# A change to a kernel

A Trainium2 kernel in raw Bass. Each change is traced through the code before it is run; then its result is given, and at the end why.

## The inputs

From the reference program:

~~~python
D_MODEL = 1024
BATCH = 1
SEQ = 512
DEPTH = 1
DA_HEADS = 8
DA_DH = 64
DA_QK = DA_HEADS * 2 * DA_DH
DA_V = DA_HEADS * 2 * DA_DH
DA_QBLOCK = 128
ROPE_THETA = 10000.0
GDN_HEADS = 8
GDN_DK = 128
GDN_DV = 128
GDN_QK = GDN_HEADS * GDN_DK
GDN_VW = GDN_HEADS * GDN_DV
GDN_CONV_DIM = 2 * GDN_QK + GDN_VW
CONV_K = 5
GDN_CHUNK = 64
N_EXPERTS = 16
EXPERT_FF = 2048
CAP_FACTOR = 2
NORM_EPS = 1e-6
IN_WIDTH = 2 * DA_QK + DA_V + GDN_CONV_DIM + GDN_VW + 4 * GDN_HEADS + 2 * D_MODEL
CHUNK = 64
Q_BLOCK = 128
A_HEADS = 4
A_HEAD_DIM = 128
A_WIDTH = A_HEADS * A_HEAD_DIM
A_KV_RANK = 128
IDX_HEADS = 8
IDX_DIM = 64
TOPK_MAX = 256
B_HEADS = 4
B_KEY_DIM = 128
B_VAL_DIM = 128
B_WIDTH = B_HEADS * B_VAL_DIM
B_FORGET = B_HEADS * B_KEY_DIM
D_MIX = A_WIDTH + B_WIDTH
REL_BUCKETS = 32
REL_MAX_DIST = 256
DEEPNORM_ALPHA = (2.0 * DEPTH) ** 0.25
DEEPNORM_BETA = (8.0 * DEPTH) ** -0.25
LN_EPS = 1e-5
RMS_EPS = 1e-6
D_IN_PROJ = int(sum(n for _, n in _SPLITS))
def setup_inputs(seed=0):
    out = dict(first_inputs(seed))
    for name, value in second_inputs(seed + 1).items():
        if name != "x":
            out[name + "_2"] = value
    return out
def setup_inputs(seed=0):
    import zlib
    import numpy as np
    out = dict(_drawn_inputs(seed))
    spreads = {}
    factors = {'gdn_norm_w': 5.323,
     'lambda_q1': 5.717,
     'lambda_k1': 8.0,
     'subln_w': 4.576,
     'norm2_w': 4.173,
     'norm_f_w': 2.734,
     'w_uk_2': 3.175,
     'kv_norm_g_2': 8.0,
     'rel_bias_2': 8.0,
     'lb_logits_2': 4.594,
     'hgrn_norm_g_2': 5.81,
     'ln_b_2': 2.87}
    for name, (base, spread) in spreads.items():
        noise = np.random.default_rng([zlib.crc32(name.encode()), seed]).standard_normal(out[name].shape)
        drawn = base * np.exp(spread * noise) if base else spread * noise
        out[name] = __import__('jax').numpy.asarray(drawn.astype(out[name].dtype))
    for name, factor in factors.items():
        out[name] = (out[name] * factor).astype(out[name].dtype)
    return out
~~~

## The kernel

This version passes the check below. Parts that the changes do not touch are left out, as marked.

~~~python
import math
from contextlib import ExitStack
import numpy as np
import concourse.bass as bass
from concourse import mybir
F32 = mybir.dt.float32
ALU = mybir.AluOpType
ACT = mybir.ActivationFunctionType
AX = mybir.AxisListType.X
P = 128
S = 512
NT = S // P
D = 1024
KD = D // P
HEADS = 8
# ... lines 16 to 69 left out
class Chain:
    def __init__(self, eng, own, counts):
        self.eng, self.own, self.counts = eng, own, counts
    def __call__(self, ins, sem=None, last=True):
# ... lines 74 to 77 left out
        if last:
            self.eng.wait_ge(sem, self.counts[key])
def build(nc, io):
    ctx = ExitStack()
    counts = {}
    with ctx:
        def sb(name, cols):
            return ctx.enter_context(nc.sbuf_tensor(name, [P, cols], F32))
# ... lines 86 to 99 left out
        up = [tab[:, T_UP + n * P:T_UP + (n + 1) * P] for n in range(NL)]
        iota = tab[:, T_IOTA:T_IOTA + CAP]
        X = sb("X", NT * D)
# ... lines 103 to 154 left out
        def load_slab(eng, slot, src, cols):
            k = src.shape[0] // P
            dst = SLB[slot][:, 0:k * cols].rearrange("p (k n) -> p k n", k=k)
            eng.dma_start(dst, src.rearrange("(k p) n -> p k n", p=P)).then_inc(slab_in[slot], 16)
            slab_n[slot] += 16
            return slab_in[slot], slab_n[slot]
        def slab(slot, k=KD, cols=512):
            return SLB[slot][:, 0:k * cols].rearrange("p (k n) -> p k n", k=k)
# ... lines 163 to 184 left out
        LO, HI, KLO, KHI = slice(0, H2), slice(H2, S), slice(0, K2), slice(K2, KD)
# ... lines 186 to 190 left out
        def left_of(src, s1, s2, s3, s4):
            return {M1: src[:, KLO, LO], M2: src[:, KHI, LO], M3: s4, M4: src[:, KHI, HI], M5: s1, M6: s2, M7: s3}
# ... lines 193 to 206 left out
        with nc.Block() as block:
            @block.sync
            def _(sp):
                def tile(t):
                    sp.dma_start(x3[:, t, :], io["x"][0, t * P:(t + 1) * P, :]).then_inc(tile_in[t], 16)
                def weights(i):
                    g = SLABS1[i]
                    src = w_in[:, g * 512:(g + 1) * 512]
                    if i:
                        load_slab(sp, i % 4, src, 512)
                        return
                    src = src.rearrange("(k p) n -> p k n", p=P)
                    sp.dma_start(slab(0)[:, 0:4, :], src[:, 0:4, :]).then_inc(first_half, 16)
                    tile(1)
                    sp.dma_start(slab(0)[:, 4:8, :], src[:, 4:8, :]).then_inc(slab_in[0], 16)
# ... lines 222 to 233 left out
                for name, n in (("norm1_w", 8), ("norm2_w", 8), ("subln_w", 1), ("gdn_norm_w", 1),
                                ("lb_logits_2", 8), ("hgrn_norm_g_2", 4)):
                    src = io[name]
                    src = src.rearrange("l (k p) -> (l k) p", p=P)
                    sp.dma_start(rows[at_row:at_row + n, P:2 * P], src).then_inc(rows_in, 16)
# ... lines 239 to 268 left out
            def _(pe):
# ... lines 270 to 298 left out
                def product(i, p):
# ... lines 300 to 308 left out
                    elif p == M6:
                        pe.wait_ge(st_sum, 2)
                        pe.wait_ge(st_t, 4 * i + 2)
                    elif p == M2:
                        pe.wait_ge(st_act, 2 * i + 1)
                    elif p == M7:
# ... lines 315 to 317 left out
                    elif p == M5:
                        pe.wait_ge(st_act, 2 * i + 2)
                    elif p == M4:
# ... lines 321 to 325 left out
                    for g in range(2):
                        cols = slice(g * P, (g + 1) * P)
                        for k in range(K2):
                            lhs, rhs = (w[:, k, cols], x_[:, k, :]) if i < NST - 1 else (x_[:, k, cols], w[:, k, :])
# ... lines 330 to 340 left out
            def _(act):
                a = A()
                nc.scalar.preload_act_table_set("natural_log_exp_and_others")
                def tile(t):
# ... lines 345 to 348 left out
                    rsqrt(a, stat[:, 8 + t:9 + t], stat[:, t:t + 1], 1.0 / D, tile_rstd)
# ... lines 350 to 477 left out
            def _(pe):
                def scores(n):
# ... lines 480 to 482 left out
                    elif n:
# ... lines 484 to 487 left out
                    for m_ in range(2):
                        rows_ = slice(64 * m_, 64 * m_ + 64)
# ... lines 490 to 640 left out
        inv = {n: sem("w_" + n) for n in ("gram", "kd", "src", "cols", "diff", "exp", "fac", "rows", "kk", "kt")}
        NC3 = 3 * HEADS
        SEQ = [u for i in range(HEADS) for u in (HEADS + i, i, 2 * HEADS + i)]
        POS = {u: p for p, u in enumerate(SEQ)}
# ... lines 645 to 660 left out
        grow = nc.dram_tensor("grow", [P, P], F32, kind="Internal").ap()
        Q32 = [slice(32 * b, 32 * b + 32) for b in range(4)]
# ... lines 663 to 666 left out
        EXTRA = [(kind, j) for kind, order in (("attn", range(KD)), ("gate", range(KD)), ("z", (0, 1, 2, 3, 5, 6, 4, 7))) for j in order]
        cut = [wab_[:, i * P:(i + 1) * P] for i in range(2)]
# ... lines 669 to 671 left out
        with nc.Block() as block:
            @block.gpsimd
            def _(pool):
# ... lines 675 to 683 left out
                for d, own, other in ((0, left, right_), (1, right_, left)):
                    g(gp.tensor_scalar(of_d(own, d), of_d(beta, d), 1.0, None, ALU.mult))
                    g(gp.memset(of_d(other, d), 1.0), inv["src"] if d else None)
# ... lines 687 to 690 left out
                pool.wait_ge(inv["cols"], 2)
# ... lines 692 to 699 left out
            def _(sp):
# ... lines 701 to 714 left out
                for i in range(HEADS):
                    matrix_rows(i)
                    if i == 3:
                        sp.wait_ge(inv["cols"], 2)
                        sp.dma_start(grow, trow).then_inc(inv["rows"], 16)
            @block.tensor
            def _(pe):
# ... lines 722 to 739 left out
                def sums(u):
# ... lines 741 to 745 left out
                    if n == 5:
                        pe.wait_ge(inv["cols"], 2)
                    pe.matmul(PS[4 + n % 2][:, :], ones, sq[n % 2], start=True, stop=True).then_inc(ss3, 1)
                def turn(u):
                    n = AT[u]
                    if u in NTH:
                        pe.wait_ge(qk_norm, NTH[u] + 1)
                        src = gk[:, u - HEADS, :]
                    else:
                        pe.wait_ge(silu_done, POS[u] + 1)
                        src = conv[POS[u] % 3]
# ... lines 757 to 760 left out
                    for t in range(NT):
                        m = pe.transpose(PS[6 + n % 2][:, t * P:(t + 1) * P], src[:, t * P:(t + 1) * P], ident)
# ... lines 763 to 772 left out
                def turn_factors():
                    pe.wait_ge(inv["src"], 1)
                    for a_ in range(3):
                        for r in (slice(0, 64), slice(64, 128)):
# ... lines 777 to 800 left out
            def _(act):
# ... lines 802 to 818 left out
                for p, u in enumerate(SEQ):
# ... lines 820 to 833 left out
                    elif p % 3 == 2:
# ... lines 835 to 838 left out
                        if i == 3:
                            a(cp(tcol, PS[5][:, 128:320], ACT.Copy), inv["cols"])
                            a(cp(trow, PS[5][:, 320:448], ACT.Copy), inv["cols"])
# ... lines 842 to 848 left out
            def _(dve):
                v = V()
                tt, stt = nc.vector.tensor_tensor, nc.vector.scalar_tensor_tensor
                def convolve(p):
# ... lines 853 to 856 left out
                    if p >= 3:
                        if SEQ[p - 3] in NTH:
                            dve.wait_ge(qk_norm, NTH[SEQ[p - 3]] + 1)
                        elif SEQ[p - 3] < HEADS:
# ... lines 861 to 913 left out
        names = ("zero", "lt_ready", "y_ready", "y_out", "upper_read", "x32", "xd_act", "xd_dve", "xop", "x64",
                 "gk_done", "gq_done", "row_read", "diff_ready", "qe_ready", "dec_ready", "ba_ready", "qd_ready", "AT_ready", "qk_ready",
                 "P_done", "P_ready", "XO_done", "XO_ready", "XOT_done", "XOT_ready", "wP_done", "wP_ready", "XX_done", "XL_ready",
                 "ks_done", "bv_ready", "rr_ready", "vn_done", "vn_ready", "vs_ready", "o_done", "s_done",
# ... lines 918 to 950 left out
        BLK = (slice(0, 64), slice(64, 128))
# ... lines 952 to 960 left out
        spent.extend([p3_done, conv_done, silu_done, sq3, ss3, rstd3, qk_norm, tr3, tr3_evac, *pre.values(),
                      *[inv[n] for n in ("gram", "kd", "src", "cols", "diff", "exp", "kk")]])
        with nc.Block() as block:
            @block.sync
            def _(sp):
                def load_piece(m):
                    kind, j = EXTRA[m]
                    if kind == "attn":
                        src = wpa[:, j * P:(j + 1) * P]
                    else:
                        c0 = (GATE_A if kind == "gate" else ZG) + j * P
                        src = w_in[:, c0:c0 + P]
# ... lines 973 to 976 left out
                    sp.dma_start(piece[m % 2], src.rearrange("(k p) n -> p k n", p=P)).then_inc(piece_in[m % 2], 16)
                def rows(n):
                    for q, d, c, heads, B, W in each(n):
# ... lines 980 to 983 left out
                        src = grow[mats(c, d, heads):mats(c, d, heads) + 4, :]
                        sp.dma_start(flat(B["RW"]), src.rearrange("(o h) t -> o (h t)", o=1).to_broadcast([P, 512])).then_inc(row_in[d], 16)
                    for q, d, c, heads, B, W in each(n):
# ... lines 987 to 990 left out
                        src = grow[64 + mats(c, d, heads):68 + mats(c, d, heads), :]
                        sp.dma_start(flat(B["BR"]), src.rearrange("(o h) t -> o (h t)", o=1).to_broadcast([P, 512])).then_inc(brow_in[d], 16)
# ... lines 993 to 1026 left out
            def _(pe):
                def project(m, to, lo=0, hi=KD):
                    if lo == 0:
                        pe.wait_ge(piece_in[m % 2], 16 * (m // 2 + 1))
                    src = oaT if EXTRA[m][0] == "attn" else hT
                    order = (*range(KD // 2, KD), *range(KD // 2)) if m == KD - 1 else range(lo, hi)
                    for k in order:
                        m_ = pe.matmul(to[:, :], piece[m % 2][:, k, :], src[:, k, :], start=(k == order[0] and lo == 0), stop=(k == order[-1] and hi == KD))
# ... lines 1035 to 1041 left out
                def more(n, i):
                    if SHARE[n] == 1 and n < len(PAIRS):
                        filler(EX0[n], *((0, KD // 2), (KD // 2, KD))[i])
                    elif extra(n, i) is not None:
# ... lines 1046 to 1059 left out
                def gram_q(n):
                    for q, d, c, heads, B, W in each(n):
                        if n:
                            pe.wait_ge(E4["qk_ready"], q - 1)
                        for i, h in enumerate(heads):
                            cs = slice(c * P, (c + 1) * P)
# ... lines 1066 to 1114 left out
                def scan_bank_free(n, q):
                    if n == 0:
                        pe.wait_ge(E4["ex_out"], KD)
                    elif goes_on(n - 1):
# ... lines 1119 to 1140 left out
                def scan_o(n):
                    for q, d, c, heads, B, W in each(n):
# ... lines 1143 to 1150 left out
                        m.then_inc(E4["o_done"], 1)
# ... lines 1152 to 1196 left out
            def _(act):
# ... lines 1198 to 1216 left out
                def decays(n):
# ... lines 1218 to 1222 left out
                    for q, d, c, heads, B, W in each(n):
                        act.wait_ge(E4["o_done"], q - 3)
                        a(cp(W["QD"], B["RW"], ACT.Exp), E4["dec_ready"])
                def diagonal(n):
                    for q, d, c, heads, B, W in each(n):
                        if d:
# ... lines 1229 to 1231 left out
                            elif n >= 2:
# ... lines 1233 to 1317 left out
            def _(dve):
# ... lines 1319 to 1333 left out
                def outputs(n):
                    for q, d, c, heads, B, W in each(n):
                        o = ogT[:, heads[0]:heads[0] + 4, c * P:(c + 1) * P]
                        dve.wait_ge(E4["o_done"], q + 1)
# ... lines 1338 to 1373 left out
                def diagonal(n):
                    for q, d, c, heads, B, W in each(n):
# ... lines 1376 to 1385 left out
                        elif n >= 2:
# ... lines 1387 to 1409 left out
                v(tt(EL, KT, EL, ALU.mult), E4["lt_ready"])
                for j in range(31):
                    ni, nj = 31 - j, j + 1
                    t_ = sub[:, 0:2 * ni * nj].rearrange("p (b i c) -> p b i c", b=2, i=ni)
                    v(tt(t_, Lv[:, j, :, nj:32].unsqueeze(3).to_broadcast([P, 2, ni, nj]),
                         Yv[:, :, j, 0:nj].unsqueeze(2).to_broadcast([P, 2, ni, nj]), ALU.mult))
                    v(tt(Yv[:, :, nj:32, 0:nj], Yv[:, :, nj:32, 0:nj], t_, ALU.subtract), E4["y_ready"] if j + 2 in FINAL else None)
                exponents(0)
                products(0)
                diagonal(0)
                filled(KD)
                for n in range(len(PAIRS) + 1):
                    now, scan, ahead = n < len(PAIRS), n >= 1, n + 1 < len(PAIRS)
                    if scan:
                        right(n - 1)
                    if now:
                        joined(n)
                    more(n, 0)
                    if now:
                        joined_T(n)
                    if scan:
                        outputs(n - 1)
                    if ahead:
                        exponents(n + 1)
                    if now:
                        corner(n)
                    if scan and goes_on(n - 1):
                        states(n - 1)
                    if ahead:
                        products(n + 1)
                        diagonal(n + 1)
                    more(n, 1)
            gate5, merge5, m5, out5 = [sem(n) for n in ("gate5", "merge5", "m5", "out5")]
            q_sum, q_wt, q_t, q_done, q_act, q_dve = [sem(n) for n in ("q_sum", "q_wt", "q_t", "q_done", "q_act", "q_dve")]
            wpg, wo = io["w_proj_gdn"][0], io["w_out"][0]
            w5 = [(7, (slab_in[7], slab_n[7]))]
            sg = SL[2][:, :].rearrange("p (k s) -> p k s", k=KD)
            nt = SL[0][:, :].rearrange("p (k s) -> p k s", k=KD)
            NQ = 4
            SLOT5 = (7, 5, 6, 4)
            sum5 = [[quarter(reg, i) for i in range(4)] for reg in (X, HT)]
            wsum5 = [[quarter(reg, at_ + i) for i in range(2)] for reg, at_ in ((SL[1], 0), (SL[1], 2), (R[5], 0), (R[5], 0))]
            ORDER5 = [(M1, M2, M6, M7, M5, M4, M3)] + [tuple(range(SEVEN))] * (NQ - 1)
            def done5(i, p):
                return SEVEN * i + ORDER5[i].index(p) + 1
            gate_pr = R[5][:, 2048:4096].rearrange("p (u s) -> p u s", u=4)
            def turned_left(src, s1, s2, s3, s4):
                return {M1: src[:, KLO, HI], M2: src[:, KHI, HI], M3: s4, M4: src[:, KHI, LO], M5: s1, M6: s2, M7: s3}
            left5 = [left_of(hT, *sum5[0]), turned_left(ogT, *sum5[1])]
            def tokens5(i, row):
                return (LO, HI)[row if i < 2 else 1 - row]
            def dest5(i, row, col):
                dst = sg[:, 4 * i:4 * i + 4, :] if i < 2 else gate_pr
                return dst[:, 2 * col:2 * col + 2, tokens5(i, row)]
            EVICT5 = (("11", "sixth", "seventh", "22", "21", "12"), ("sixth", "seventh", "22", "21", "12"),
                      ("sixth", "11", "seventh", "22", "21", "12"), ("sixth", "11", "seventh", "22", "21", "12"))
            def dve5(i, what):
                return sum(len(e) for e in EVICT5[:i]) + EVICT5[i].index(what) + 1
            def act5(i, what):
                return i + 1 + (i > 1 or what == "11")
            n2row = R[4][:, 3072:4096]
            h2 = R[5][:, :].rearrange("p (t d) -> p t d", t=NT)
            Sel = [R[4][:, 2048 + i * 512:2560 + i * 512].rearrange("p (t n) -> p t n", t=NT) for i in range(2)]
            NPAIR = NE // 2
            XC = [R[4][:, i * 1024:(i + 1) * 1024].rearrange("p (k n) -> p k n", k=KD) for i in range(2)]
            junk2 = R[4][:, 2048:3072]
            affT, mx8 = R[4][0:NE, 2048:2560], R[4][0:NE, 2560:2568]
            posT = R[4][0:NE, 3072:3584]
            STc = R[4][:, 3072:3584].rearrange("p (t n) -> p t n", t=NT)
            SelW = R[4][:, 3584:4096].rearrange("p (t n) -> p t n", t=NT)
            SG = [HT[:, 0:512], HT[:, 512:1024]]
            H = HT[:, 1024:2048].rearrange("p (j n) -> p j n", j=2)
            HTE = HT[:, 2048:3072].rearrange("p (c n) -> p c n", c=8)
            YP = HT[:, 3072:4096]
            wr = wab_[:, 0:KD * NE].rearrange("p (k e) -> p k e", k=KD)
            lg, posm = sa, G
# ... lines 1486 to 1492 stand in the diff
            NR = len(RING)
            PER = 12
            DOWN = (0, 2, 1, 3)
            ring_in = [sem(f"ring_in{i}") for i in range(NR)]
            first_bank = lambda c: PS[(4, 5, 6, 7, 2, 3, 4, 5)[c]][:, 0:P]
            GB, UB, TB, DB, OB = (PS[0], PS[1]), (PS[2], PS[3]), PS[4], PS[5], (PS[6], PS[7])
            w2 = io["w_in_2"][0]
            PROJ2 = [("b_f", B_F), ("b_q", B_Q), ("a_iq", A_IQ), ("b_i", B_I), ("a_q", A_Q), ("a_gate", A_GATE), ("b_gate", B_GATE)]
            MISC = P + 64 + 8
            wm = R[3][:, 0:KD * MISC].rearrange("p (k n) -> p k n", k=KD)
            nfrow = R[1][:, 0:D]
            consts_in = sem("consts_in")
            w_uk = tab[:, T_LE:T_LE + 512].rearrange("p (h r) -> p h r", h=4)
            onehot = R[1][0:32, 2560:2560 + REL]
            rb = R[1][0:32, 3200:3204]
            kvrow = stat128
            def load2(eng, i):
                name, c0 = PROJ2[i]
                load_slab(eng, i % 2, w2[:, c0:c0 + 512], 512)
                after2[i] = slab_n[i % 2]
            after2 = {}
            quarter_in = []
            def free_ring(eng, buf):
                eng.wait_ge(E7["used"], max(r for r in range(NE * PER) if RING[r % NR] is buf) + 1)
            def expert_slab(eng, r):
                x, part = r // PER, r % PER
                if part < 8:
                    w, rows, f0 = (w_gate, w_up)[part // 4], 256, part % 4 * 256
# ... lines 1521 to 1532 stand in the diff
                for k in range(4):
                    eng.dma_start(RING[r % NR][:, k * D:(k + 1) * D], src[:, k * D:(k + 1) * D]).then_inc(slab_in[4 + k], 16)
                    slab_n[4 + k] += 16
                    quarter_in.append((slab_in[4 + k], slab_n[4 + k]))
            spent.extend([inv["fac"], inv["rows"], inv["kt"], *piece_in, first_done, *row_in, *brow_in,
                          *[E4[n] for n in E4 if n not in ("qq4", "sq4", "ss4", "rstd4", "og_ready")]])
            @block.sync
            def _(sp):
                halves = lambda src, n: src[:, n * 512:(n + 1) * 512]
                sp.wait_ge(E4["o_done"], 2 * len(PAIRS))
                sp.dma_start(wr, io["w_router"][0].rearrange("(k p) e -> p k e", p=P)).then_inc(E6["wr"], 16)
                for slot, src in ((5, halves(w_in[:, GATE_G:GATE_G + D], 1)), (6, halves(wpg, 0)), (4, halves(wpg, 1)),
                                  (0, halves(wo, 0)), (1, halves(wo, 1))):
                    if slot == 4:
                        sp.wait_ge(E4["sq4"], HEADS)
                    elif slot == 0:
                        sp.wait_ge(E4["og_ready"], HEADS)
                    elif slot == 1:
                        sp.wait_ge(q_done, 2 * SEVEN)
                    w5.append((slot, load_slab(sp, slot, src, 512)))
                sp.dma_start(x3, io["x"][0].rearrange("(t p) d -> p t d", p=P)).then_inc(x_in, 16)
                for r in range(NE * PER):
                    if r == 0:
                        sp.wait_ge(q_done, NQ * SEVEN)
                    elif r == 2:
                        sp.dma_start(n2row, io["norm2_w"].to_broadcast([P, D])).then_inc(E6["n2"], 16)
                    elif r == 4:
# ... lines 1560 to 1566 stand in the diff
                sp.dma_start(nfrow, io["norm_f_w"].unsqueeze(0).to_broadcast([P, D])).then_inc(consts_in, 16)
                sp.dma_start(onehot, io["table"][0:32, T_BUCKET:T_BUCKET + REL]).then_inc(consts_in, 16)
                sp.dma_start(rb, io["rel_bias_2"]).then_inc(consts_in, 16)
                sp.dma_start(kvrow, io["kv_norm_g_2"].to_broadcast([P, P])).then_inc(consts_in, 16)
                sp.dma_start(w_uk, io["w_uk_2"][0].rearrange("h d r -> d h r")).then_inc(consts_in, 16)
                free_ring(sp, R[3])
                for to, c, n in ((0, A_CKV, P), (P, A_IK, 64), (P + 64, A_IW, 8)):
                    sp.dma_start(wm[:, :, to:to + n], w2[:, c:c + n].rearrange("(k p) n -> p k n", p=P)).then_inc(consts_in, 16)
            @block.gpsimd
            def _(pool):
                g = G_()
                sub = nc.gpsimd.tensor_tensor
                for i in (2, 3):
                    slot, (sm, val) = w5[i]
                    w = slab(slot)
                    t1_, t2_ = wsum5[i]
                    pool.wait_ge(sm, val)
                    if i == 3:
                        pool.wait_ge(q_done, done5(2, M5))
                    else:
                        pool.wait_ge(E4["og_ready"], HEADS)
                    g(sub(t1_, w[:, KLO, HI], w[:, KLO, LO], ALU.subtract), q_t)
                    g(sub(t2_, w[:, KHI, HI], t1_, ALU.subtract), q_t)
                    g(sub(w[:, KLO, HI], w[:, KHI, HI], w[:, KLO, HI], ALU.subtract), q_t)
                    pool.wait_ge(q_done, done5(i, M1))
                    g(sub(w[:, KLO, LO], w[:, KHI, LO], t2_, ALU.subtract), q_t)
                clear_spent(pool)
                g(nc.gpsimd.memset(gl[:, 63:64], 0.0))
                clean.append((pool_link, counts[id(pool_link)]))
            @block.tensor
            def _(pe):
                def sums(h):
                    pe.wait_ge(E4["sq4"], h + 1)
                    if h >= 4:
                        pe.wait_ge(E4["rstd4"], h - 3)
                    pe.matmul(PS[4 + h % 4][:, :], ones, nt[:, h, :], start=True, stop=True).then_inc(E4["ss4"], 1)
                def product(i, p):
                    slot, (sm, val) = w5[i]
                    x_, w = left5[i // 2][p], right_of(slab(slot), *wsum5[i])[p]
                    aside = i == 0 and p == M2
                    bank_ = bank2(PS[2 if aside else 2 * (i % 2) + p % 2][:, :])
                    sums_, wsum, wsums_ = 4 * (i // 2), (q_wt, q_t)[i // 2], 4 * (i % 2)
                    if p == M1:
                        pe.wait_ge(sm, val)
                        if i == 0:
                            pe.wait_ge(E4["XL_ready"], 2 * len(PAIRS))
                        if i == 1:
                            pe.wait_ge(q_dve, dve5(0, "11"))
                        if i >= 2:
                            pe.wait_ge(q_dve, dve5(i - 2, "12"))
                            pe.wait_ge(E4["og_ready"], HEADS)
                    elif p == M6:
                        pe.wait_ge(q_sum, sums_ + 2)
                        pe.wait_ge(wsum, wsums_ + 2)
                    elif p == M2:
                        if not aside:
                            pe.wait_ge(q_act, act5(i, "one"))
                    elif p == M7:
                        pe.wait_ge(q_sum, sums_ + 3)
                        pe.wait_ge(wsum, wsums_ + 3)
                        pe.wait_ge(q_dve, dve5(i, "sixth"))
                    elif p == M5:
                        if i == 0:
                            pe.wait_ge(q_act, act5(i, "one"))
                        elif i == 1:
                            pe.wait_ge(q_act, act5(i, "11"))
                        else:
                            pe.wait_ge(q_dve, dve5(i, "11"))
                    elif p == M4:
                        pe.wait_ge(wsum, wsums_ + 4)
                        pe.wait_ge(q_dve, dve5(i, "seventh"))
                    else:
                        pe.wait_ge(q_sum, sums_ + 4)
                        pe.wait_ge(q_dve, dve5(i, "22"))
                    for g in range(2):
                        for k in range(K2):
                            m = pe.matmul(bank_[:, g, :], w[:, k, g * P:(g + 1) * P], x_[:, k, :], start=((aside or p in OPENS) and g == k == 0),
                                          stop=(k == K2 - 1), skip_group_check=True)
                    m.then_inc(q_done, 1)
                for i in range(NQ):
                    for p in ORDER5[i]:
                        product(i, p)
                        if (i, p) == (0, M2):
                            pe.wait_ge(E4["ex_dve"], len(EXTRA) - KD)
                            pe.wait_ge(E4["o_ready"], 2 * len(PAIRS))
                        if i == 0 and p in (M2, M6, M7, M5):
                            h = 2 * (M2, M6, M7, M5).index(p)
                            sums(h)
                            sums(h + 1)
                def out_proj(u):
                    t, n = u // 2, u % 2
                    slot, (sm, val) = w5[4 + n]
                    if t == 0:
                        pe.wait_ge(sm, val)
                    pe.wait_ge(merge5, KD - 1 if u < 2 else KD)
                    if u >= 4:
                        pe.wait_ge(out5, u - 3)
                    for k in range(KD):
                        m = pe.matmul(PS[u % 4][:, :], mT[:, k, t * P:(t + 1) * P], slab(slot)[:, k, :],
                                      start=(k == 0), stop=(k == KD - 1))
                    m.then_inc(m5, 1)
                def turn_x(t):
                    pe.wait_ge(out5, 2 * t + 2)
                    for hf in range(2):
                        if t:
                            pe.wait_ge((E6["low"], E6["t_evac"])[hf], t)
                        else:
                            pe.wait_ge(merge5, KD)
                        for k in range(4):
                            m = pe.transpose(PS[4 + hf][:, k * P:(k + 1) * P], x3[:, t, (4 * hf + k) * P:(4 * hf + k + 1) * P], ident)
                        m.then_inc(E6["t_done"], 1)
                def logits(t):
                    if t == 0:
                        pe.wait_ge(E6["wrn"], 1)
                    pe.wait_ge(E6["low"], t + 1)
                    pe.wait_ge(E6["t_evac"], t + 1)
                    for k in range(KD):
                        m = pe.matmul(PS[6][:, t * NE:(t + 1) * NE], hT[:, k, t * P:(t + 1) * P], wr[:, k, :],
                                      start=(k == 0), stop=(k == KD - 1))
                    m.then_inc(E6["lg_done"], 1)
                for t in range(NT):
                    out_proj(2 * t)
                    if t:
                        turn_x(t - 1)
                    out_proj(2 * t + 1)
                    if t:
                        logits(t - 1)
                turn_x(NT - 1)
                logits(NT - 1)
                pe.wait_ge(*clean[0])
                pe.wait_ge(E6["aff"], 1)
                for t in range(NT):
                    m = pe.transpose(PS[7][0:NE, t * P:(t + 1) * P], aff3[:, t, :], ident)
                m.then_inc(E6["affT"], 1)
                pe.wait_ge(E6["late"], 1)
                warm_up(pe, WARM_ROUTER, PS[0][:, 0:P])
                pe.wait_ge(E6["keep"], 1)
                for t in range(NT):
                    m = pe.transpose(PS[4][:, t * NE:(t + 1) * NE], posT[:, t * P:(t + 1) * P], ident[0:NE, 0:NE])
                m.then_inc(E6["pos"], 1)
                def first_gather(j, k):
                    pe.wait_ge(E6["sel"], 1)
                    for t in range(NT):
                        m = pe.matmul(first_bank(2 * j + k), h2[:, t, 256 * j + k:256 * (j + 1):2],
                                      Sel[0][:, t, :], start=(t == 0), stop=(t == NT - 1))
                    m.then_inc(E7["xg"], 1)
                def gather(q, hf):
                    pe.wait_ge(E6["sel"], q + 1)
                    for c in range(4):
                        j, k = (4 * hf + c) // 2, c % 2
                        for t in range(NT):
                            m = pe.matmul(OB[hf][:, c * P:(c + 1) * P], h2[:, t, 256 * j + k:256 * (j + 1):2],
                                          Sel[q % 2][:, t, :], start=(t == 0), stop=(t == NT - 1))
# ... lines 1720 to 1727 stand in the diff
                    for j in range(4):
                        opening = x == 0 and part == 0
                        if opening and j == 0:
                            first_gather(0, 0)
                        w = arrive(x, part + j).rearrange("p (k n) -> p k n", k=2)
                        for k in range(2):
                            first, last = j == 0 and k == 0, j == 3 and k == 1
                            if opening:
                                if not last:
                                    first_gather(j + k, 1 - k)
                                pe.wait_ge(E7["xc"], 2 * j + k + 1)
                            for n in range(2):
# ... lines 1740 to 1747 stand in the diff
                    for c in range(4):
                        m = pe.transpose(TB[:, c * P:(c + 1) * P], H[:, j, c:512:4], ident)
                    m.then_inc(E7["tp_done"], 1)
                def down(x, n):
                    quarters = x == NE - 1 and n == 3
                    if quarters:
                        r = x * PER + 8 + n
                        w = RING[r % NR][:, :].rearrange("p (k n) -> p k n", k=4)
                    else:
                        w = arrive(x, 8 + n).rearrange("p (k n) -> p k n", k=4)
                    if n % 2 == 0:
                        pe.wait_ge(E7["tp_evac"], 2 * x + n // 2 + 1)
                    if n == 0 and x:
                        pe.wait_ge(E7["y"], x)
                    half, c0 = DOWN[n] // 2, DOWN[n] % 2 * 4
                    for k in range(4):
                        hk = HTE[:, c0 + k, half * CAP:(half + 1) * CAP]
                        first, last = n == 0 and k == 0, n == 3 and k == 3
                        if quarters:
                            pe.wait_ge(*quarter_in[k])
                        pe.matmul(DB[0:CAP, :], hk, w[:, k, 0:512], start=first, stop=last)
                        m = pe.matmul(DB[CAP:P, :], hk, w[:, k, 512:1024], start=first, stop=last)
                    m.then_inc(E7["used"], 1)
                for q in range(NPAIR):
                    if q:
                        pe.wait_ge(E7["xc"], 2 * q + 8)
                    for e in range(2):
                        x = 2 * q + e
                        wide(GB, x, 0)
                        if e == 1:
                            pe.wait_ge(E7["selw"], q + 1)
                            if q + 1 < NPAIR:
                                pe.wait_ge(E7["xc"], 2 * q + 9)
                            for t in range(NT):
                                m = pe.transpose(OB[0][:, t * P:(t + 1) * P], SelW[:, t, :], ident)
                            m.then_inc(E7["st"], 1)
                        wide(UB, x, 4)
                        if q + 1 < NPAIR:
                            if q:
                                pe.wait_ge(E7["o_free"], 8 * q)
                            gather(q + 1, e)
                        turn(x, 0)
                        down(x, 0)
                        down(x, 1)
                        turn(x, 1)
                        down(x, 2)
                        down(x, 3)
                    if q == NPAIR - 1:
                        break
                    pe.wait_ge(E7["y"], 2 * q + 2)
                    pe.wait_ge(E7["stc"], q + 1)
                    if q + 1 < NPAIR:
                        pe.wait_ge(E7["xc"], 2 * q + 10)
                    for n in range(2 * NT):
                        t, half = n // 2, n % 2
                        if n >= 2:
                            pe.wait_ge(E7["o_free"], 8 * q + n - 1)
                        pe.matmul(OB[half][:, :], STc[:, t, :], YP[:, half * 512:(half + 1) * 512], start=True, stop=True)\
                          .then_inc(E7["o_done"], 1)
            @block.scalar
            def _(act):
                a = A()
                nc.scalar.preload_act_table_set("natural_log_exp_and_others")
                def norm(h):
                    act.wait_ge(E4["ss4"], h + 1)
                    rsqrt(a, nt[:, h, :], PS[4 + h % 4][:, :], 1.0 / P, E4["rstd4"], 0, LN_QK)
                def square(h):
                    a(nc.scalar.activation(nt[:, h, :], ogT[:, h, :], ACT.Square))
                    a(nc.scalar.activation(gq[:, h, :], gq[:, h, :], ACT.Square, scale=math.sqrt(EPS) * P), E4["qq4"])
                def first(i):
                    act.wait_ge(q_done, done5(i, M1))
                    if i == NQ - 1:
                        act.wait_ge(merge5, 3)
                    a(nc.scalar.activation(dest5(i, 1, 0), bank2(PS[2 * (i % 2)][:, :]), ACT.Copy), q_act)
                def corner(i):
                    act.wait_ge(q_done, done5(i, M2))
                    a(nc.scalar.activation(dest5(i, 0, 0), bank2(PS[2 * (i % 2)][:, :]), ACT.Copy), q_act)
                def tanh(i):
                    act.wait_ge(q_dve, dve5(i, "12"))
                    half = sg[:, 4 * i:4 * i + 4, :]
                    a(nc.scalar.activation(half, half, ACT.Tanh, scale=0.5), gate5)
# ... lines 1829 to 1844 left out
                for t in range(NT):
# ... lines 1846 to 1850 left out
                    rsqrt(a, stat[:, 8 + t:9 + t], stat[:, t:t + 1], 1.0 / D, E6["rstd"])
# ... lines 1852 to 1855 left out
                def gathered(q, hf):
                    act.wait_ge(E7["xg"], 2 * q + hf + 7)
                    nc.scalar.activation(XC[q % 2][:, 4 * hf:4 * hf + 4, :], OB[hf][:, :].rearrange("p (k n) -> p k n", k=4),
                                         ACT.Copy).then_inc(E7["xc"], 1)
                for c in range(KD):
                    act.wait_ge(E7["xg"], c + 1)
                    nc.scalar.activation(XC[0][:, c, :], first_bank(c), ACT.Copy).then_inc(E7["xc"], 1)
                for x in range(NE):
                    for j in range(2):
                        act.wait_ge(E7["used"], PER * x + 4)
                        nc.scalar.activation(SG[j], GB[j][:, :], ACT.Silu).then_inc(E7["silu"], 1)
                    if x // 2 + 1 < NPAIR:
                        gathered(x // 2 + 1, x % 2)
                    for j in range(2):
                        act.wait_ge(E7["tp_done"], 2 * x + j + 1)
                        nc.scalar.activation(HTE[:, 4 * j:4 * j + 4, :], TB[:, :].rearrange("p (c n) -> p c n", c=4), ACT.Copy)\
                          .then_inc(E7["tp_evac"], 1)
                nc.scalar.preload_act_table_set("natural_log_exp_and_others")
            @block.vector
            def _(dve):
# ... lines 1876 to 1913 left out
                def merge(i, row, col):
                    units = slice(4 * (i - 2) + 2 * col, 4 * (i - 2) + 2 * col + 2)
# ... lines 1916 to 2019 left out
                for q in range(NPAIR):
                    if 1 <= q < NPAIR - 1:
                        dve.wait_ge(E7["xg"], 2 * q + 6)
                        select(q + 1)
                    for e in range(2):
                        x = 2 * q + e
                        for j in range(2):
                            dve.wait_ge(E7["used"], PER * x + 8)
                            dve.wait_ge(E7["silu"], 2 * x + j + 1)
                            tt(H[:, j, :], SG[j], UB[j][:, :], ALU.mult).then_inc(E7["h"], 1)
                            if e == 0 and j == 1:
                                tt(SelW.rearrange("p t (e c) -> p t e c", e=2), sel_of(q), of_pair(aff3, q), ALU.mult).then_inc(E7["selw"], 1)
                        dve.wait_ge(E7["used"], PER * x + 12)
                        rows = slice(e * CAP, (e + 1) * CAP)
                        nc.vector.tensor_copy(YP[rows, 0:512], DB[0:CAP, :])
                        nc.vector.tensor_copy(YP[rows, 512:1024], DB[CAP:P, :]).then_inc(E7["y"], 1)
                        if e == 0:
                            dve.wait_ge(E7["st"], q + 1)
                            nc.vector.tensor_copy(STc, OB[0][:, :].rearrange("p (t n) -> p t n", t=NT)).then_inc(E7["stc"], 1)
                    if q == NPAIR - 1:
                        break
                    for n in range(2 * NT):
                        t, half = n // 2, n % 2
                        xs = x3[:, t, half * 512:(half + 1) * 512]
                        dve.wait_ge(E7["o_done"], 8 * q + n + 1)
                        tt(xs, xs, OB[half][:, :], ALU.add).then_inc(E7["o_free"], 1)
            E8 = {n: sem("f_" + n) for n in ("o_done", "add", "rstd", "x", "t_done", "t_evac", "high", "misc", "free")}
# ... lines 2047 to 2096 left out
            E10 = {n: sem("i_" + n) for n in ("dot", "relu", "used", "f", "fr", "row", "out", "in")}
# ... lines 2098 to 2120 left out
            junk = R[5][:, 0:D]
# ... lines 2122 to 2125 left out
            spent.extend([gate5, merge5, m5, out5, q_sum, q_wt, q_t, q_done, q_act, q_dve, *E6.values(), *E7.values(), *ring_in,
# ... lines 2127 to 2157 left out
            def _(pool):
                g = G_()
                pool.wait_ge(E7["used"], NE * PER)
# ... lines 2161 to 2187 left out
            def _(pe):
                def last_pair(t):
                    if t == 3:
                        pe.wait_ge(E8["add"], 2)
                    for half in range(2):
                        pe.matmul(pair(t)[half][:, :], STc[:, t, :], YP[:, half * 512:(half + 1) * 512], start=True, stop=True)\
                          .then_inc(E8["o_done"], 1)
# ... lines 2195 to 2212 left out
                pe.wait_ge(E7["stc"], NPAIR)
                pe.wait_ge(E7["tp_evac"], 2 * NE)
# ... lines 2215 to 2230 left out
                def index_dots(n):
# ... lines 2232 to 2240 left out
                    for half in range(2):
                        r = slice(64 * half, 64 * half + 64)
                        m = pe.matmul(PS[6 + half][:, 0:W], iqT[r, h // 2, t * P:(t + 1) * P], ik2[r, 0:W], start=True, stop=True)
# ... lines 2244 to 2314 left out
                def q_lat(h):
                    if h == 0:
                        pe.wait_ge(E9["evac"], UNIT["a_q", 3] + 1 - FIRST)
                    elif h == 1:
# ... lines 2319 to 2342 left out
                def product(i, p):
# ... lines 2344 to 2348 left out
                    elif p == M6:
# ... lines 2350 to 2353 left out
                    elif p == M2:
                        pe.wait_ge(z_act, 2 * i + 1)
                    elif p == M7:
# ... lines 2357 to 2359 left out
                    elif p == M5:
                        pe.wait_ge(z_act, 2 * i + 2)
                    elif p == M4:
# ... lines 2363 to 2396 left out
            def _(act):
                a = A()
                def tile(t):
                    act.wait_ge(E8["add"], 2 * t + 2)
                    a(nc.scalar.activation(junk, x3[:, t, :], ACT.Square, accum_out=stat[:, t:t + 1]))
                    rsqrt(a, stat[:, 8 + t:9 + t], stat[:, t:t + 1], 1.0 / D, E8["rstd"])
# ... lines 2403 to 2477 left out
                for n in range(FIRST, len(UNITS)):
# ... lines 2479 to 2485 left out
                    elif name == "b_i":
# ... lines 2487 to 2513 left out
                    for m in dots_after(n):
                        W = (ITEMS[m][0] + 1) * P
                        act.wait_ge(E10["dot"], m + 1)
                        if 2 <= m < 8:
                            act.wait_ge(E10["used"], m - 1)
                        elif m >= 8:
                            act.wait_ge(E10["used"], max(8, m - 3))
# ... lines 2521 to 2533 left out
            def _(dve):
                v = V()
                tt, ts, stt = nc.vector.tensor_tensor, nc.vector.tensor_scalar, nc.vector.scalar_tensor_tensor
                def add_pair(t):
                    for half in range(2):
                        xs = x3[:, t, half * 512:(half + 1) * 512]
                        dve.wait_ge(E8["o_done"], 2 * t + half + 1)
                        v(tt(xs, xs, pair(t)[half][:, :], ALU.add), E8["add"])
# ... lines 2542 to 2544 left out
                dve.wait_ge(E7["o_free"], 2 * NT * (NPAIR - 1))
# ... lines 2546 to 2649 left out
                def weigh(n):
# ... lines 2651 to 2655 left out
                    if h == 0:
                        v(ts(sc, rel(n)[:, 0:W], w, None, ALU.mult), E10["used"])
                    else:
                        v(stt(sc, rel(n)[:, 0:W], w, sc, ALU.mult, ALU.add), E10["used"])
# ... lines 2660 to 2681 left out
                for i in range(1, NL + 1):
                    if i == 2:
                        evict(2, "21")
                    elif i == 3:
# ... lines 2686 to 2715 left out
                        sem_ = E12["S"] if h == 3 else None
# ... lines 2717 to 2744 left out
        lgrow, lbrow = R[4][:, 0:D], R[4][:, D:2 * D]
        sqr, fin = R[1][:, 0:D], R[1][:, D:2 * D]
        E11 = {n: sem("j_" + n) for n in ("s", "lm", "exp", "p", "t", "te", "o", "oe", "v", "g")}
        E13 = {n: sem("l_" + n) for n in ("og", "rows", "y", "x", "sum", "nm", "var", "out", "st")}
        NU2 = 4 * NT
        TILES = [3, 2, 1, 0]
        PV, UP, Y = PS[4], PS[5], PS[6:8]
        with nc.Block() as block:
            @block.sync
            def _(sp):
                sp.dma_start(lgrow, io["ln_g_2"].to_broadcast([P, D])).then_inc(E13["rows"], 16)
                sp.dma_start(lbrow, io["ln_b_2"].to_broadcast([P, D])).then_inc(E13["rows"], 16)
                for n in range(2 * NT):
                    t, half = TILES[n // 2], n % 2
                    cols = slice(half * 512, (half + 1) * 512)
                    sp.wait_ge(E13["out"], n + 1)
                    sp.dma_start(io["out"][0, t * P:(t + 1) * P, cols], x3[:, t, cols]).then_inc(E13["st"], 16)
                sp.wait_ge(E13["st"], 16 * 2 * NT)
# ... lines 2763 to 2836 left out
            def _(act):
# ... lines 2838 to 2857 left out
                def spread(i):
# ... lines 2859 to 2861 left out
                    rsqrt(a, s[:, 4:5], s[:, 3:4], 1.0 / D, E13["var"], eps=LN_EPS)
# ... lines 2863 to 2884 left out
            def _(dve):
# ... lines 2886 to 2899 left out
                def out(i):
                    tok = slice(TILES[i] * P, (TILES[i] + 1) * P)
# ... lines 2902 to 2907 left out
                def centre(i):
# ... lines 2909 to 2912 left out
                    v(ts(s[:, 2:3], s[:, 0:1], s[:, 1:2], -1.0 / D, ALU.add, ALU.mult), E13["nm"])
                    v(stt(fin, x3[:, TILES[i], :], s[:, 2:3], lgrow, ALU.add, ALU.mult))
                def finish(i):
                    s = gg[:, 8 * i:8 * i + 8]
                    dve.wait_ge(E13["var"], i + 1)
                    for n in range(2):
                        cols = slice(n * 512, (n + 1) * 512)
                        v(stt(x3[:, TILES[i], cols], fin[:, cols], s[:, 4:5], lbrow[:, cols], ALU.mult, ALU.add), E13["out"])
# ... lines 2921 to 2948 left out
def kernel(**inputs):
# ... lines 2950 to 2954 left out
    io = {name: nc.dram_tensor(name, a.shape, mybir.dt.from_np(a.dtype), kind="ExternalInput").ap()
          for name, a in arrays.items()}
    io["scratch"] = nc.dram_tensor("scratch", [4, P * REL], F32, kind="Internal").ap()
    io["out"] = nc.dram_tensor("y", [1, S, D], F32, kind="ExternalOutput").ap()
# ... lines 2959 to 2961 left out
~~~

## The check

Each version is built for the chip and then run in the instruction-level simulator with its race detector on. The run must end, and the outputs must be finite and agree with the reference within bounds. A version can fail by a data race, a semaphore race, a deadlock, NaN or inf, wrong values, a read of memory that it has not written, or a refusal by the build. The simulator fills memory that was never written with NaN and refuses most reads of bytes that still belong to an earlier tile.

## Change 1, to the kernel above

~~~diff
--- before.py
+++ after.py
@@ -1486,7 +1486,7 @@
             lg3, aff3, posm3 = (ap.rearrange("p (t e) -> p t e", t=NT) for ap in (lg, aff, posm))
             names = ("late", "n2", "wr", "rstd", "low", "t_done", "t_evac", "lg_done", "lgm", "exp", "aff", "affT", "wrn", "keep", "pos", "sel")
             E6 = {n: sem("r_" + n) for n in names}
-            names = ("xg", "xc", "selw", "st", "stc", "used", "half", "silu", "h", "tp_done", "tp_evac", "y", "o_done", "o_free")
+            names = ("xg", "xc", "selw", "st", "stc", "used", "silu", "h", "tp_done", "tp_evac", "y", "o_done", "o_free")
             E7 = {n: sem("e_" + n) for n in names}
             w_gate, w_up, w_down = io["w_gate"][0], io["w_up"][0], io["w_down"][0]
             RING = [R[1], R[2], R[3], SL[3], SL[2], SL[0], SL[1], R[6]]
@@ -1521,12 +1521,6 @@
                 else:
                     w, rows, f0 = w_down, 512, DOWN[part - 8] * 512
                 src = w[x, f0:f0 + rows, :].rearrange("(p k) n -> p (k n)", p=P)
-                if NR <= r < NR + 4:
-                    for k in range(2):
-                        eng.wait_ge(*((E7["used"], r - NR + 1) if k else (E7["half"], r - NR + 1)))
-                        cols = slice(k * 2 * D, (k + 1) * 2 * D)
-                        eng.dma_start(RING[r % NR][:, cols], src[:, cols]).then_inc(ring_in[r % NR], 16)
-                    return
                 if r < NE * PER - 1:
                     eng.dma_start(RING[r % NR][:, :], src).then_inc(ring_in[r % NR], 16)
                     return
@@ -1560,7 +1554,7 @@
                         sp.wait_ge(merge5, KD)
                     elif r == 5:
                         sp.wait_ge(m5, 2 * NT)
-                    elif r >= NR + 4:
+                    elif r >= NR:
                         sp.wait_ge(E7["used"], r - NR + 1)
                     expert_slab(sp, r)
                 free_ring(sp, R[1])
@@ -1720,8 +1714,7 @@
                     m.then_inc(E7["xg"], 1)
                 def arrive(x, part):
                     r = x * PER + part
-                    halves_ = 1 if r >= NR and r % NR < 4 else 0
-                    pe.wait_ge(ring_in[r % NR], 16 * (r // NR + 1 + halves_))
+                    pe.wait_ge(ring_in[r % NR], 16 * (r // NR + 1))
                     return RING[r % NR][:, :]
                 def wide(banks, x, part):
                     toks = slice(x % 2 * CAP, (x % 2 + 1) * CAP)
@@ -1740,8 +1733,6 @@
                                 for half in range(2):
                                     m = pe.matmul(banks[n][half * CAP:(half + 1) * CAP, :], XC[x // 2 % 2][:, 2 * j + k, toks],
                                                   w[:, k, (2 * half + n) * 512:(2 * half + n + 1) * 512], start=first, stop=last)
-                            if opening and k == 0:
-                                m.then_inc(E7["half"], 1)
                         m.then_inc(E7["used"], 1)
                 def turn(x, j):
                     pe.wait_ge(E7["h"], 2 * x + j + 1)
~~~

### Trace

1. The hunks in order.
 - Hunk 1 drops the name "half" from the list that makes `E7`, so one semaphore `e_half` fewer is created.
 - Hunk 2 removes from `expert_slab` the branch for `NR <= r < NR + 4`, which loaded each of slabs 8 to 11 as two DMAs of 2·D columns, the first waiting on `E7["half"]`, the second on `E7["used"]`.
 - Hunk 3 changes the sync loop guard from `r >= NR + 4` to `r >= NR`, with the wait `E7["used"] >= r - NR + 1`.
 - Hunk 4 removes `halves_` from `arrive`, so the wait is `16 * (r // NR + 1)` on `ring_in[r % NR]`.
 - Hunk 5 removes the increment of `E7["half"]` in `wide`.

2. Ring constants. `RING = [R[1], R[2], R[3], SL[3], SL[2], SL[0], SL[1], R[6]]`, so NR = 8. PER = 12, NE = 16 (N_EXPERTS), so slabs r run 0 to 191. The removed branch covered r = 8, 9, 10, 11 in slots 0 to 3.

3. Does any wait or increment on "half" survive? The increments were in `wide` (removed) and the waits in `expert_slab` (removed). `E7` is otherwise used through names "used", "xg", "xc", "selw", "st", "stc", "silu", "h", "tp_done", "tp_evac", "y", "o_done", "o_free", all in the new list. `spent.extend([... *E6.values(), *E7.values(), *ring_in,` takes the values, whatever they are. Parts left out might name `E7["half"]`; the printed diff removes a producer and consumer as a pair, and nothing printed remains. Clearing follows the dictionary, so no index by count appears in print.

4. Increments of `ring_in` per slot. Before: slot 0 received 16 for r = 0, 32 for r = 8 (two halves), 16 for r = 16. That is why `halves_` added one for r >= 8 and r % 8 < 4. After: slab r in slot s gets one DMA with `.then_inc(ring_in[r % NR], 16)`, for r < 191. For r = 0 the wait is 16; r = 8 waits 32, having 16+16; r = 16 waits 48; r = 100, slot 4, 100 // 8 + 1 = 13, wait 208, with thirteen slabs 4, 12, ..., 100 loaded. Last regular slab: r = 190, slot 6, 23 + 1 = 24, wait 384. Slot 7 has r = 7, ..., 183 as ring loads, 23 of them; r = 191 goes by quarters to `slab_in[4 + k]`. In `down`, `quarters = x == NE - 1 and n == 3` gives r = 15·12 + 11 = 191, which bypasses `arrive`. Counts agree.

5. Can a wait on `ring_in` be met by different increments? A slot's second DMA is issued only after `used >= r - NR + 1`. For r = 8 that is `used >= 1`: the PE finished slab 0, which it began after `ring_in[0] >= 16`. So the two DMAs in one slot are never both in flight, and full counts stay separate. The Trainium skill's DMA page warns that two DMAs in flight on one semaphore can mislead a wait; here that does not arise, whereas formerly two half DMAs shared it and both were awaited by a total.

6. Does the sync guard chain still handle special r? The order is `if r == 0`, `elif r == 2`, `elif r == 4`, `elif r == 5`, `elif r >= NR`. Values 0, 2, 4 and 5 lie below 8, so r = 8 to 11 now reach the last arm: `used >= 1`, 2, 3, 4. r = 191 waits `used >= 184`. Slabs 1, 3, 6 and 7 keep no wait of their own, as before, with sync order behind the earlier waits.

7. What does `E7["used"]` count? In `wide`, `m.then_inc(E7["used"], 1)` stands in the `for j` loop, once per slab: 4 for the gate, 4 for the up, and `down` gives 1 per n, 4 in all. That is 12 per expert, matching `PER * x + 4`, `+ 8`, `+ 12` on the other engines. After the k loop `m` is the last matmul of that slab (k = 1, n = 1, half = 1). The indentation of the removed `if opening and k == 0:` is at the k level, and `m.then_inc(E7["used"], 1)` remains at the j level, one level out. So the increment lands after both k halves.
 Matmuls complete in program order by the tensor engine page, so `used >= 1` means every matmul of slab 0 has read both halves of R[1].

8. One increment per instruction? Formerly for k = 0 `m` carried `half`, and for k = 1 `used`. Now the k = 0 last matmul carries none. No consumer of that count is left. `m` in `wide` is reassigned in each inner trip, and `first_gather` has its own local `m`. Closed.

9. Deadlock by the later load? r = 8 needs `used >= 1`. The PE's slab 0 needs `ring_in[0] >= 16`, `first_gather` calls and `E7["xc"]` values. Does any of that depend on sync issuing r >= 8? `first_gather` waits `E6["sel"] >= 1`, which comes from the router chain: it needs `x_in`, E6 "wr" and "n2", whose DMAs are issued before r = 0 or at r = 2. `xc` comes from the scalar engine after `xg`. None requires slab 8. Slabs 0 to 7 are issued without `used`.
 Steady state: the PE on slab r = 8 (expert 0, `down` n = 0) waits `ring_in[0] >= 32`; sync issued it after `used >= 1`, reached after slab 0. In general sync's slab r waits for PE slab r − 8, earlier in PE order. No cycle. At r = 191, `used >= 184` comes from slab 183. Good.

10. `down` slabs and slab 8 order. `part >= 8` for r = 8: `w_down`, rows 512, `DOWN[0] * 512 = 0`; `src` is `(p k) n -> p (k n)` with k = 4, n = 1024, 4096 columns, equal to 4·D. The full DMA writes `RING[0][:, :]`. Is that width 4096? `RING[r % NR][:, k * D:(k + 1) * D]` for k up to 3 and the former halves `slice(k * 2 * D, ...)` cover 4096, and the same full-width form serves slabs 0 to 7 in the same buffers, gate slabs being k = 2 by 2048 columns, also 4096. Shapes hold.

11. Other readers of slots 0 to 3 (R[1], R[2], R[3], SL[3]) when slabs 8 to 11 land: the old first halves were written earlier than now, so the new writes are only later, apart from the second half, which had the same wait. No new overlap can arise on those buffers. `free_ring` waits on the max r in that buffer, +1, of `used`, unaffected: for R[1], r = 184, `used >= 185`; for R[3], slab 186, 187.

12. Does the later write disturb `slab_n` or `quarter_in`? The removed branch returned before touching them, and only r = 191 touches them: 4 entries, still four. A later `ring_in` consumer? `spent` clears `ring_in`; final totals fall by 16 in slots 0 to 3, and clears do not depend on values in print. Clear ordering: the gpsimd block waits `E7["used"] >= NE * PER`, after the PE's waits have passed. Dropping `half` removes a semaphore whose last waiter was sync, so nothing needs it for ordering.

13. The removed wait on `half` also ordered sync's DMAs in time; every remaining wait for r = 8 to 11 is the stronger one. After r = 11 the wait for r = 12 is `used >= 5`, as before. The change delays loads, and affects speed only.

14. Weighing: counts in `ring_in` and `used` agree at the first, middle and last trips, no name is left dangling in print, and shapes match. The riskiest access is the whole-buffer write of slab 8 over slab 0, closed by `sp.wait_ge(E7["used"], r - NR + 1)` now reached for r = 8. Unseen lines that might name `E7["half"]` are the only remaining doubt. Forecast: the version passes.

Verdict before the run: it passes the check (chance of passing: 96 in 100).

### Result

The version passed the check. It also gave the right result on a Trainium2 chip.

## Why change 1 passed

A near version failed with a data race:

~~~text
RaceCondition: Single-core race (core 0)
WRITE(R3) without proper synchronization with prior op WRITE(R3) that updates ring_in2 to 16, but this WRITE only waited on ring_in2 >= 0. Both are SDMA packets (numbered per (queue, engine) ring, over the whole run, in the order their producers registered them): prior is packets on HWDGE queue of SP (qSPDynamicHW) engines 0,1,2,3,4,5,6,7,8,9,10,11,12,13,14,15 (#160 on engine 0); current is packets on HWDGE queue of SP (qSPDynamicHW) engines 0,1,2,3,4,5,6,7,8,9,10,11,12,13,14,15 (#168 on engine 0): same ring (engine 0), but no packet from #160 up to (not including) #168 carries DMB or WB, and  [cut]
[cut]
~~~

From that version to this one:

~~~diff
--- before.py
+++ after.py
@@ -1555,5 +1555,5 @@
                     elif r == 5:
                         sp.wait_ge(m5, 2 * NT)
-                    elif r >= NR + 4:
+                    elif r >= NR:
                         sp.wait_ge(E7["used"], r - NR + 1)
                     expert_slab(sp, r)
@@ -1715,6 +1715,5 @@
                 def arrive(x, part):
                     r = x * PER + part
-                    halves_ = 1 if r >= NR and r % NR < 4 else 0
-                    pe.wait_ge(ring_in[r % NR], 16 * (r // NR + 1 + halves_))
+                    pe.wait_ge(ring_in[r % NR], 16 * (r // NR + 1))
                     return RING[r % NR][:, :]
                 def wide(banks, x, part):
~~~

The place most easily broken was the guard of the sync loop. Once the special load of slabs 8 to 11 was gone from `expert_slab`, those slabs had no wait of their own and depended on `elif r >= NR:` with `sp.wait_ge(E7["used"], r - NR + 1)`.

For r = 10, slot 2 (`RING[2]` is `R[3]`), this means `used >= 3`. The PE raises that only after finishing slab 2, which it starts after `ring_in[2]` has reached 16. So the earlier DMA has landed and been read before the new write is issued.

The near version still had `elif r >= NR + 4:`. There r = 8 to 11 matched no arm and were issued unguarded. The message fits r = 10 over r = 2: a write of R3 against the prior R3 write "that updates ring_in2 to 16", with the current one having "only waited on ring_in2 >= 0". Why R3 is named rather than slot 0 or 1 is not shown.

The rule comes from the message and from the Trainium skill on DMA: the same queue or ring does not order two DMA writes of the same bytes; here the awaited completion semaphore does. On a chip, an unguarded slab could also overwrite weights not yet read (not run).

The trace in hindsight. The forecast was right. Step 6 decided it: r = 8 to 11 reach the last arm and wait for `used` of 1 to 4. Step 5 gives the chain from `used` back to the landed DMA, and steps 4 and 7 recount correctly: 16 per slab, 12 per expert. Steps 3 and 12 rested on left-out lines for any other use of `half`, and step 9 rested partly on the left-out router chain; the pass settles that the build finds no missing name and that the run ends.

To carry over. When a special-case load that carried its own waits is removed from a buffer ring, check that the general guard starts at the first reused slot, so that every reload waits for the consumer of the previous slab rather than relying on queue order.
